# Fused HGRN2 and short-convolution block: split-precision matmuls, Winograd column pairs and PE-paced deferred work

A Trainium2 kernel in Tile, reviewed for correctness before it was run.

## The reference

~~~python
import jax, jax.numpy as jnp
from jax import lax
import numpy as np
D_MODEL = 1024
BATCH = 1
SEQ = 1024
DEPTH = 1
CHUNK = 64
D_MIX = D_MODEL
D_HGRN = D_MIX // 2
D_CONV = D_MIX - D_HGRN
HGRN_HEAD_DIM = 128
HGRN_HEADS = D_HGRN // HGRN_HEAD_DIM
CONV_WIDTH = 3
CONV_GROUPS = 8
EPS = 1e-6
IN_COLS = 4 * D_HGRN + 4 * D_CONV
kernel_name = "hgrn2_shortconv_parallel_hybrid"
def rmsnorm(x, g):
    xf = x.astype(jnp.float32)
    y = xf * lax.rsqrt(jnp.mean(xf * xf, axis=-1, keepdims=True) + EPS)
    return (y * g.astype(jnp.float32)).astype(x.dtype)
def grouped_rmsnorm(x, g, n_groups):
    bsz, s, w = x.shape
    xf = x.astype(jnp.float32).reshape(bsz, s, n_groups, w // n_groups)
    y = xf * lax.rsqrt(jnp.mean(xf * xf, axis=-1, keepdims=True) + EPS)
    return (y.reshape(bsz, s, w) * g.astype(jnp.float32)).astype(x.dtype)
def hgrn2_chunkwise(q, log_f, k, v):
    bsz, s, h, dk = q.shape
    dv = v.shape[-1]
    nc = s // CHUNK
    def split(t):
        return t.reshape(bsz, nc, CHUNK, h, t.shape[-1]).transpose(0, 3, 1, 2, 4)
    q, log_f, k, v = (split(t).astype(jnp.float32) for t in (q, log_f, k, v))
    b = jnp.cumsum(log_f, axis=3)
    g = b[..., -1:, :]
    q_dec = q * jnp.exp(b)
    k_inv = k * jnp.exp(-b)
    k_end = k * jnp.exp(g - b)
    causal = jnp.tril(jnp.ones((CHUNK, CHUNK), dtype=bool))
    scores = jnp.einsum('bhnck,bhnsk->bhncs', q_dec, k_inv)
    scores = jnp.where(causal, scores, 0.0)
    o_intra = jnp.einsum('bhncs,bhnsv->bhncv', scores, v)
    chunk_update = jnp.einsum('bhnsk,bhnsv->bhnkv', k_end, v)
    chunk_decay = jnp.exp(g[..., 0, :])
    def step(state, inp):
        dec, upd = inp
        return dec[..., None] * state + upd, state
    s0 = jnp.zeros((bsz, h, dk, dv), jnp.float32)
    _, s_before = lax.scan(step, s0, (jnp.moveaxis(chunk_decay, 2, 0),
                                      jnp.moveaxis(chunk_update, 2, 0)))
    s_before = jnp.moveaxis(s_before, 0, 2)
    o_inter = jnp.einsum('bhnck,bhnkv->bhncv', q_dec, s_before)
    o = o_intra + o_inter
    return o.transpose(0, 2, 3, 1, 4).reshape(bsz, s, h, dv)
def causal_depthwise_conv(u, w):
    c = u.shape[-1]
    return lax.conv_general_dilated(
        u, w.astype(u.dtype)[:, None, :], window_strides=(1,),
        padding=[(CONV_WIDTH - 1, 0)],
        dimension_numbers=('NWC', 'WIO', 'NWC'), feature_group_count=c)
def setup_inputs(seed: int = 0) -> dict:
    key = jax.random.key(seed)
    ks = jax.random.split(key, 9)
    f32 = jnp.float32
    x = jax.random.normal(ks[0], (BATCH, SEQ, D_MODEL), f32)
    norm_gain = 1.0 + 0.02 * jax.random.normal(ks[1], (DEPTH, D_MODEL), f32)
    w_in = jax.random.normal(ks[2], (DEPTH, D_MODEL, IN_COLS), f32) * D_MODEL ** -0.5
    lb_logits = 1.0 + 0.1 * jax.random.normal(ks[3], (DEPTH + 1, D_HGRN), f32)
    conv_w = jax.random.normal(ks[4], (DEPTH, CONV_WIDTH, D_CONV), f32) * CONV_WIDTH ** -0.5
    hgrn_norm_gain = 1.0 + 0.02 * jax.random.normal(ks[5], (DEPTH, D_HGRN), f32)
    conv_norm_gain = 1.0 + 0.02 * jax.random.normal(ks[6], (DEPTH, D_CONV), f32)
    w_out = jax.random.normal(ks[7], (DEPTH, D_MIX, D_MODEL), f32) * D_MIX ** -0.5
    final_norm_gain = 1.0 + 0.02 * jax.random.normal(ks[8], (D_MODEL,), f32)
    return {"x": x, "norm_gain": norm_gain, "w_in": w_in, "lb_logits": lb_logits,
            "conv_w": conv_w, "hgrn_norm_gain": hgrn_norm_gain,
            "conv_norm_gain": conv_norm_gain, "w_out": w_out,
            "final_norm_gain": final_norm_gain}
def reference(x, norm_gain, w_in, lb_logits, conv_w, hgrn_norm_gain,
              conv_norm_gain, w_out, final_norm_gain):
    bsz, s, _ = x.shape
    lower_bounds = jnp.cumsum(jax.nn.softmax(lb_logits.astype(jnp.float32), axis=0), axis=0)
    splits = [D_HGRN, 2 * D_HGRN, 3 * D_HGRN, 4 * D_HGRN,
              4 * D_HGRN + D_CONV, 4 * D_HGRN + 2 * D_CONV, 4 * D_HGRN + 3 * D_CONV]
    for l in range(DEPTH):
        h = rmsnorm(x, norm_gain[l])
        proj = jnp.einsum('bsd,dc->bsc', h, w_in[l])
        q, f_logit, i_in, z_a, u, gate_b, gate_c, z_b = jnp.split(proj, splits, axis=-1)
        lb = lower_bounds[l]
        f = lb + (1.0 - lb) * jax.nn.sigmoid(f_logit.astype(jnp.float32))
        log_f = jnp.log(f)
        k = 1.0 - f
        hs = (bsz, s, HGRN_HEADS, HGRN_HEAD_DIM)
        o_a = hgrn2_chunkwise(q.reshape(hs), log_f.reshape(hs), k.reshape(hs), i_in.reshape(hs))
        o_a = grouped_rmsnorm(o_a.reshape(bsz, s, D_HGRN).astype(x.dtype),
                              hgrn_norm_gain[l], HGRN_HEADS)
        o_a = o_a * jax.nn.silu(z_a)
        y_b = gate_b * causal_depthwise_conv(gate_c * u, conv_w[l])
        o_b = grouped_rmsnorm(y_b, conv_norm_gain[l], CONV_GROUPS) * jax.nn.silu(z_b)
        mixed = jnp.concatenate([o_a, o_b], axis=-1)
        x = x + jnp.einsum('bsc,cd->bsd', mixed, w_out[l])
    return rmsnorm(x, final_norm_gain)
_drawn_inputs = setup_inputs
def setup_inputs(seed=0):
    import zlib
    import numpy as np
    out = dict(_drawn_inputs(seed))
    spreads = {}
    factors = {}
    for name, (base, spread) in spreads.items():
        noise = np.random.default_rng([zlib.crc32(name.encode()), seed]).standard_normal(out[name].shape)
        drawn = base * np.exp(spread * noise) if base else spread * noise
        out[name] = __import__('jax').numpy.asarray(drawn.astype(out[name].dtype))
    for name, factor in factors.items():
        out[name] = (out[name] * factor).astype(out[name].dtype)
    return out
~~~

## The kernel

A first version; none has passed the check yet.

The kernel computes the whole hybrid block on one core. Value columns are computed directly in three float32r passes, and the other projections use a seven-product Winograd scheme over token and feature halves. A `Stream` object counts matmuls and releases deferred work (row normalisation, recurrence steps, group norms) at chosen points of the PE order, so that PE stays busy. Row statistics of the first token half come from row-major loads of `x`, and those of the second half come from a ones-matmul.

~~~python
import heapq
from contextlib import ExitStack
import concourse.bass as bass
import concourse.tile as tile
from concourse import mybir
from concourse.masks import make_identity
from concourse._compat import with_exitstack
F32 = mybir.dt.float32
F32R = mybir.dt.float32r
I32 = mybir.dt.int32
AF = mybir.ActivationFunctionType
ALU = mybir.AluOpType
PSUM = bass.MemoryType.PSUM
P = 128
D = 1024
S = 1024
NK = D // P
NT = S // P
W = 512
NH = 4
CH = 64
EPS = 1e-6
NWARM = 8
STEP = 18
NLAG = 24
AHEAD = 200
TLAG = 6
C_NG, C_HLB, C_CW, C_CG, C_HG = 0, 8, 16, 28, 32
NCOL = 36
A11, A12, A22, S1, S2, S3, S4 = range(7)
class Stream:
    def __init__(self, nc):
        self.T, self.n, self.heap, self.seq = nc.tensor, 0, [], 0
    def mm(self, *args, **kw):
        self.T.matmul(*args, **kw)
        self.n += 1
        if self.heap and self.heap[0][0] <= self.n:
            heapq.heappop(self.heap)[2]()
    def later(self, delay, fn):
        heapq.heappush(self.heap, (self.n + delay, self.seq, fn))
        self.seq += 1
    def flush(self):
        while self.heap:
            heapq.heappop(self.heap)[2]()
@with_exitstack
def hybrid_block(ctx: ExitStack, tc: tile.TileContext, xT, x, wv, wpair, wout, cols, fgain, out):
    nc = tc.nc
    A, V, G, T = nc.scalar, nc.vector, nc.gpsimd, nc.tensor
    const = ctx.enter_context(tc.tile_pool(name="const", bufs=1))
    hip = ctx.enter_context(tc.tile_pool(name="hip", bufs=5))
    lop = ctx.enter_context(tc.tile_pool(name="lop", bufs=5))
    rawp = ctx.enter_context(tc.tile_pool(name="rawp", bufs=4))
    tpool = ctx.enter_context(tc.tile_pool(name="tpool", bufs=3))
    tmp = ctx.enter_context(tc.tile_pool(name="tmp", bufs=11))
    qk = ctx.enter_context(tc.tile_pool(name="qk", bufs=2))
    sm = ctx.enter_context(tc.tile_pool(name="sm", bufs=2))
    dram = ctx.enter_context(tc.tile_pool(name="dram", bufs=2, space=bass.MemoryType.DRAM))
    psa = ctx.enter_context(tc.tile_pool(name="psa", bufs=1, space=PSUM))
    psb = ctx.enter_context(tc.tile_pool(name="psb", bufs=4, space=PSUM))
    ctx.enter_context(tc.manual_schedule(engines={mybir.EngineType.PE, mybir.EngineType.SP}))
    pe = Stream(nc)
    def t512(name):
        return tmp.tile([P, W], F32, tag="tmp", name=name)
    def bank_a(i, name):
        return psa.tile([P, W], F32, tag=f"ps{i}", name=name)
    def f32(ap):
        return ap.bitcast(F32)
    XH = const.tile([P, 7, 4, W], F32R, name="XH")
    XL = const.tile([P, 7, 4, W], F32R, name="XL")
    rst = const.tile([P, NT], F32, name="rst")
    vo = const.tile([P, NT, W], F32, name="vo")
    mb = const.tile([P, 4, S], F32, name="mb")
    col = const.tile([P, NCOL], F32, name="col")
    epsc = const.tile([P, 1], F32, name="epsc")
    ones = const.tile([P, 1], F32, name="ones")
    fz = const.tile([P, 2, W], F32, name="fz")
    rstart = const.tile([P, 2, W], F32, name="rstart")
    ident = const.tile([P, P], F32, name="ident")
    pa = [bank_a(t, f"pv{t}") for t in range(4)]
    V.memset(rstart, 0.0)
    V.memset(epsc, EPS)
    V.memset(ones, 1.0)
    for _ in range(NWARM):
        T.matmul(pa[3][:, :P], rstart[:, 0, :P], rstart[:, 0, :P], start=True, stop=True)
    make_identity(nc, ident)
    x0 = {}
    def x_at(hf, k):
        return x0[k] if hf == 0 else mb[:, k % 4, (k // 4) * W:(k // 4 + 1) * W]
    def v_parts(hf, k):
        b = ((S2, S1), (S3, S4))[hf][k // 4]
        return XH[:, b, k % 4, :], XL[:, b, k % 4, :]
    wvs = {}
    def split(hi, lo, src, eng=V):
        A.copy(hi, src)
        eng.tensor_tensor(lo, src, f32(hi), op=ALU.subtract)
    def load_wv(k):
        if k < 4:
            hi, lo = XH[:, A22, k, :], XL[:, A22, k, :]
        else:
            hi = hip.tile([P, W], F32R, tag="hi", name=f"wvh{k}")
            lo = lop.tile([P, W], F32R, tag="lo", name=f"wvl{k}")
        raw = rawp.tile([P, W], F32, tag="raw", name=f"wv{k}")
        nc.sync.dma_start(raw, wv[k])
        split(hi, lo, raw)
        wvs[k] = hi, lo
    sqacc = []
    def load_x(hf, k):
        if hf == 0:
            x0[k] = t512(f"x0_{k}")
        at = x_at(hf, k)
        hi, lo = v_parts(hf, k)
        g = col[:, C_NG + k:C_NG + k + 1]
        nc.sync.dma_start(at, xT[k, :, hf * W:(hf + 1) * W])
        if hf == 0 and k == 0:
            nc.sync.dma_start(col, cols)
        A.activation(hi, at, AF.Copy, scale=g)
        V.scalar_tensor_tensor(lo, at, g, f32(hi), op0=ALU.mult, op1=ALU.subtract)
        if hf == 1:
            sq = qk.tile([P, W], F32, tag="kh" if k == 0 else "qh", name=f"sx{k}")
            A.activation(sq, at, AF.Square)
            if k == 0:
                sqacc.append(sq)
            else:
                G.tensor_tensor(sqacc[0], sqacc[0], sq, op=ALU.add)
    ssx = const.tile([P, 4], F32, name="ssx")
    def row_sum(t):
        xr = vo[:, 2 * t:2 * t + 2, :]
        nc.sync.dma_start(xr, x[t * P:(t + 1) * P, :].rearrange("p (a c) -> p a c", c=W))
        A.activation(xr, xr, AF.Square, accum_out=ssx[:, t:t + 1])
    def stats(hf):
        src = ssx
        if hf == 1:
            src = psb.tile([P, 4], F32, tag="ps", name="pst")
            for t in range(4):
                T.matmul(src[:, t:t + 1], sqacc[0][:, t * P:(t + 1) * P], ones, start=True, stop=True)
        r = rst[:, 4 * hf:4 * hf + 4]
        with tc.high_priority(AHEAD):
            A.activation(r, src, AF.Sqrt, bias=epsc, scale=1.0 / D)
            V.reciprocal(r, r)
    def normalise(hf):
        pr = psb.tile([P, W], F32, tag="ps", name=f"pr{hf}")
        for t in range(4):
            T.transpose(pr[:, t * P:(t + 1) * P], rst[:, 4 * hf + t:4 * hf + t + 1].to_broadcast([P, P]), ident)
        for k in (0, 4, 1, 5, 2, 6, 3, 7):
            at = x_at(hf, k)
            with tc.high_priority(AHEAD):
                V.scalar_tensor_tensor(at, at, col[:, C_NG + k:C_NG + k + 1], pr, op0=ALU.mult, op1=ALU.mult)
    def split_a(b, eng):
        for k in range(4):
            at = x_at(*{A11: (0, k), A12: (0, k + 4), A22: (1, k + 4)}[b])
            split(XH[:, b, k, :], XL[:, b, k, :], at, eng)
    def x_sums(which, eng=V):
        for k in range(4):
            a11, a12, a21, a22 = x_at(0, k), x_at(0, k + 4), x_at(1, k), x_at(1, k + 4)
            a, b, op, to, place = {
                S1: (a21, a22, ALU.add, a22, S1), S3: (a11, a21, ALU.subtract, a21, S3),
                S2: (a22, a11, ALU.subtract, a11, S2), S4: (a12, a11, ALU.subtract, a12, S4)}[which]
            if which == S3:
                V.tensor_tensor(to, a, b, op=op)
            else:
                eng.tensor_tensor(to, a, b, op=op)
                split(XH[:, place, k, :], XL[:, place, k, :], to)
    def split_s3():
        for k in range(4):
            split(XH[:, S3, k, :], XL[:, S3, k, :], x_at(1, k))
    def v_mms(hf, tiles, k):
        xh, xl = v_parts(hf, k)
        wh, wl = wvs[k]
        for t, p_ in enumerate(tiles):
            c = slice(t * P, (t + 1) * P)
            pe.mm(p_, xh[:, c], wh, start=(k == 0), stop=False)
            pe.mm(p_, xh[:, c], wl, start=False, stop=False)
            pe.mm(p_, xl[:, c], wh, start=False, stop=(k == NK - 1))
    def v_out(hf, tiles):
        for t, p_ in enumerate(tiles):
            A.activation(vo[:, 4 * hf + t, :], p_, AF.Copy, scale=rst[:, 4 * hf + t:4 * hf + t + 1])
    pe.later(7 * 12 + 6, lambda: normalise(0))
    for k in range(NK):
        load_wv(k)
        load_x(0, k)
        if 2 <= k < 6:
            row_sum(k - 2)
        v_mms(0, pa, k)
    stats(0)
    for k in range(NK):
        load_x(1, k)
    pe.later(28, lambda: stats(1))
    pe.later(36, lambda: normalise(1))
    pb = [psb.tile([P, W], F32, tag="ps", name=f"pv{t}") for t in range(4, 7)]
    mask = const.tile([P, P], F32, name="mask")
    G.memset(mask, 1.0)
    G.affine_select(out=mask, in_=mask, pattern=[[1, P]], compare_op=ALU.is_ge, fill=0.0, base=0,
                    channel_multiplier=-1)
    bones = const.tile([P, 2], F32, name="bones")
    G.memset(bones, 0.0)
    G.memset(bones[0:64, 0:1], 1.0 / 64)
    G.memset(bones[64:128, 1:2], 1.0 / 64)
    G.memset(fz, 0.0)
    NS = 3
    scbuf = [const.tile([P, P], F32, name=f"sc{i}") for i in range(NS)]
    for s_ in scbuf:
        G.memset(s_, 0.0)
    lbt = const.tile([P, 4, NH], F32, name="lbt")
    l0, l1 = col[:, C_HLB:C_HLB + NH], col[:, C_HLB + NH:C_HLB + 2 * NH]
    V.tensor_tensor(lbt[:, 0], l0, l1, op=ALU.max)
    V.tensor_tensor(lbt[:, 1], l0, lbt[:, 0], op=ALU.subtract)
    V.tensor_tensor(lbt[:, 2], l1, lbt[:, 0], op=ALU.subtract)
    ex = const.tile([P, 2, NH], F32, name="ex")
    A.activation(ex, lbt[:, 1:3], AF.Exp)
    V.tensor_tensor(lbt[:, 3], ex[:, 0], ex[:, 1], op=ALU.add)
    V.reciprocal(lbt[:, 3], lbt[:, 3])
    lb = const.tile([P, NH], F32, name="lb")
    V.tensor_tensor(lb, ex[:, 0], lbt[:, 3], op=ALU.mult)
    oml = const.tile([P, NH], F32, name="oml")
    V.tensor_scalar(oml, lb, -1.0, 1.0, op0=ALU.mult, op1=ALU.add)
    noml = const.tile([P, NH], F32, name="noml")
    V.tensor_scalar(noml, oml, -1.0, None, op0=ALU.mult)
    npair = wpair.shape[0]
    wops = {}
    def prep(n):
        b = {}
        for name, i in (("b11", 0), ("b12", 1), ("b21", 3), ("b22", 2)):
            b[name] = rawp.tile([P, W], F32, tag="raw", name=f"{name}_{n}")
            nc.sync.dma_start(b[name], wpair[n, i])
        ops = {}
        def part(name, src):
            hi = hip.tile([P, W], F32R, tag="hi", name=f"h{name}_{n}")
            lo = lop.tile([P, W], F32R, tag="lo", name=f"l{name}_{n}")
            split(hi, lo, src)
            ops[name] = hi, lo
        def diff(name, a, b_, eng):
            t = tpool.tile([P, W], F32, tag="t", name=f"{name}_{n}")
            eng.tensor_tensor(t, a, b_, op=ALU.subtract)
            return t
        part("B11", b["b11"])
        t1 = diff("t1", b["b12"], b["b11"], G)
        part("T1", t1)
        part("B21", b["b21"])
        t2 = diff("t2", b["b22"], t1, V)
        part("T2", t2)
        part("B22", b["b22"])
        t4 = diff("t4", b["b21"], t2, G)
        part("T4", t4)
        part("T3", diff("t3", b["b22"], b["b12"], V))
        wops[n] = ops
    def product(ps, a, w, first):
        wh_, wl_ = w
        more = {} if first else {"skip_group_check": True}
        for k in range(4):
            c = slice(k * P, (k + 1) * P)
            pe.mm(ps, wh_[:, c], XH[:, a, k, :], start=(first and k == 0), stop=False, **more)
            pe.mm(ps, wh_[:, c], XL[:, a, k, :], start=False, stop=False, **more)
            pe.mm(ps, wl_[:, c], XH[:, a, k, :], start=False, stop=(k == 3), **more)
    free = [0, 1, 2, 3]
    def pair(n, c11, c12, c22, c21, mid=None):
        ops = wops.pop(n)
        ib, id_, ia, ie = free
        free[:] = [ia, id_, ie, ib]
        def keep(name, ps):
            t = t512(f"{name}_{n}")
            A.copy(t, ps)
            return t
        b = bank_a(ib, f"pb_{n}")
        product(b, A11, ops["B11"], True)
        m1 = keep("m1", b)
        d = bank_a(id_, f"pd_{n}")
        product(d, S1, ops["T1"], True)
        m5 = keep("m5", d)
        a = bank_a(ia, f"pa_{n}")
        product(a, A12, ops["B21"], True)
        c11(a, m1)
        if n + 1 < npair:
            prep(n + 1)
        elif mid is not None:
            mid()
        product(b, S2, ops["T2"], False)
        u2 = keep("u2", b)
        product(d, S4, ops["B22"], False)
        c12(d, u2)
        e = bank_a(ie, f"pe_{n}")
        product(e, A22, ops["T4"], True)
        m4 = keep("m4", e)
        product(b, S3, ops["T3"], False)
        c22(b, m5)
        c21(b, m4)
    def add(out_, ps, t):
        V.tensor_tensor(out_, ps, t, op=ALU.add)
    def head(h, n):
        gates = [None, None]
        gts = sm.tile([P, NT, 2], F32, tag="gt", name=f"gt{h}")
        qhs = [qk.tile([P, W], F32, tag="qh", name=f"qh{h}_{hf}") for hf in range(2)]
        lbc, omc, nomc = lb[:, h:h + 1], oml[:, h:h + 1], noml[:, h:h + 1]
        def forget(hf):
            def on(ps, t):
                nm = f"{h}_{hf}"
                s_ = t512(f"f{nm}")
                add(s_, ps, t)
                A.activation(s_, s_, AF.Sigmoid)
                sv, fv, rv = [v.rearrange("p (a c) -> p a c", c=CH) for v in (s_, fz[:, hf], rstart[:, hf])]
                A.activation(rv[:, :, 0], sv[:, :, 0], AF.Identity, scale=omc, bias=lbc)
                A.activation(fv[:, :, 1:], sv[:, :, 1:], AF.Identity, scale=omc, bias=lbc)
                kh = qk.tile([P, W], F32, tag="kh", name=f"kh{nm}")
                A.activation(kh, s_, AF.Identity, scale=nomc, bias=omc)
                e = t512(f"e{nm}")
                V.tensor_tensor_scan(e, fz[:, hf], rstart[:, hf], 0.0, op0=ALU.mult, op1=ALU.add)
                ei = t512(f"ei{nm}")
                for c0 in range(0, W, W // 4):
                    V.reciprocal(ei[:, c0:c0 + W // 4], e[:, c0:c0 + W // 4])
                ev = e.rearrange("p (a b c) -> p a b c", b=2, c=CH)
                eiv = ei.rearrange("p (a b c) -> p a b c", b=2, c=CH)
                gt = gts[:, 4 * hf:4 * hf + 4]
                A.copy(gt, ev[:, :, :, CH - 1])
                G.tensor_tensor(kh, kh, ei, op=ALU.mult)
                khv = kh.rearrange("p (a b c) -> p a b c", b=2, c=CH)
                G.tensor_tensor(khv[:, :, 0, :], khv[:, :, 0, :], gt[:, :, 0:1].to_broadcast([P, 4, CH]), op=ALU.mult)
                G.tensor_tensor(ev[:, :, 0, :], ev[:, :, 0, :], eiv[:, :, 0, CH - 1:CH].to_broadcast([P, 4, CH]),
                                op=ALU.mult)
                gates[hf] = kh, e
            return on
        def query(hf):
            def on(ps, t):
                add(qhs[hf], ps, t)
            return on
        pair(n, forget(0), query(0), query(1), forget(1))
        for hf in range(2):
            V.tensor_tensor(qhs[hf], qhs[hf], gates[hf][1], op=ALU.mult)
        gg = sm.tile([P, NT - 1], F32, tag="gg", name=f"gg{h}")
        V.tensor_tensor(gg, gts[:, 0:NT - 1, 1], gts[:, 1:NT, 0], op=ALU.mult)
        kts, states, decayed = {}, {}, {}
        def scores(pr):
            hf, a = divmod(pr, 4)
            n_ = f"{h}_{pr}"
            kp, qp = gates[hf][0][:, a * P:(a + 1) * P], qhs[hf][:, a * P:(a + 1) * P]
            psc = psb.tile([P, 2, P], F32, tag="ps", name=f"psc{n_}")
            T.matmul(psc[:, 0], kp, qp, start=True, stop=True)
            T.transpose(psc[:, 1], kp, ident)
            kts[pr] = sm.tile([P, P], F32, tag="kt", name=f"kt{n_}", bufs=3)
            A.copy(kts[pr], psc[:, 1])
            V.copy_predicated(scbuf[(h * NT + pr) % NS], mask.bitcast(I32), psc[:, 0])
        def combine(pr):
            hf, a = divmod(pr, 4)
            n_ = f"{h}_{pr}"
            qp = qhs[hf][:, a * P:(a + 1) * P]
            vp = vo[:, pr, h * P:(h + 1) * P]
            sc, state = scbuf[(h * NT + pr) % NS], states.get(pr)
            po = psb.tile([P, 2, P], F32, tag="ps", name=f"po{n_}")
            if pr < NT - 1:
                T.matmul(po[:, 1], kts[pr], vp, start=True, stop=True)
            if state is not None:
                T.matmul(po[:, 0], qp, state, start=True, stop=False)
            T.matmul(po[:, 0], sc, vp, start=(state is None), stop=True)
            if pr < NT - 1:
                st = sm.tile([P, P], F32, tag="state", name=f"st{n_}")
                g = gg[:, pr:pr + 1]
                with tc.high_priority(AHEAD):
                    if state is None:
                        V.tensor_scalar(st, po[:, 1], g, None, op0=ALU.mult)
                    else:
                        V.scalar_tensor_tensor(st, po[:, 1], g, decayed[pr], op0=ALU.mult, op1=ALU.add)
                states[pr + 1] = st
                if pr < NT - 2:
                    decayed[pr + 1] = sm.tile([P, P], F32, tag="dec", name=f"dec{n_}")
                    A.activation(decayed[pr + 1], st, AF.Copy, scale=gg[:, pr + 1:pr + 2])
            A.copy(vp, po[:, 0])
            sq = sm.tile([P, P], F32, tag="sq", name=f"sq{n_}", bufs=1)
            A.activation(sq, po[:, 0], AF.Square, accum_out=ssa[:, h, pr:pr + 1])
            if pr < NT - 1:
                pe.later(STEP, lambda: combine(pr + 1))
                if pr < NT - 2:
                    pe.later(1, lambda: scores(pr + 2))
            else:
                head_norm(h)
        pe.later(12, lambda: scores(0))
        pe.later(12 + STEP // 2, lambda: scores(1))
        pe.later(12 + STEP, lambda: combine(0))
    ssa = const.tile([P, NH, NT], F32, name="ssa")
    def head_norm(h):
        s = ssa[:, h, :]
        A.activation(s, s, AF.Sqrt, bias=epsc, scale=1.0 / P)
        V.reciprocal(s, s)
        for hf in range(2):
            ov = vo[:, 4 * hf:4 * hf + 4, h * P:(h + 1) * P]
            G.tensor_tensor(ov, ov, s[:, 4 * hf:4 * hf + 4].unsqueeze(2).to_broadcast([P, 4, P]), op=ALU.mult)
    def conv_y(j, hf):
        return mb[:, j, hf * W:(hf + 1) * W]
    def conv_in(j, n):
        cw = [col[:, C_CW + 3 * j + i:C_CW + 3 * j + i + 1] for i in range(3)]
        us = [t512(f"us{j}_{hf}") for hf in range(2)]
        def conv(hf):
            y, cu = conv_y(j, hf), us[hf]
            A.activation(y, cu, AF.Copy, scale=cw[2])
            for i in (1, 2):
                V.scalar_tensor_tensor(y[:, i:], cu[:, :W - i], cw[2 - i], y[:, i:], op0=ALU.mult, op1=ALU.add)
                if hf == 1:
                    V.scalar_tensor_tensor(y[:, :i], us[0][:, W - i:], cw[2 - i], y[:, :i], op0=ALU.mult, op1=ALU.add)
        c1 = t512(f"c{j}_1")
        def on_c0(ps, t):
            c0 = t512(f"c{j}_0")
            add(c0, ps, t)
            V.tensor_tensor(us[0], us[0], c0, op=ALU.mult)
            conv(0)
        def on_u1(ps, t):
            add(us[1], ps, t)
            V.tensor_tensor(us[1], us[1], c1, op=ALU.mult)
        pair(n, lambda ps, t: add(us[0], ps, t), on_c0, lambda ps, t: add(c1, ps, t), on_u1)
        conv(1)
    def conv_out(j, n):
        cg = col[:, C_CG + j:C_CG + j + 1]
        def norm(hf, sq):
            pss = psb.tile([P, 2, 4], F32, tag="ps", name=f"pss{j}_{hf}")
            for t in range(4):
                T.matmul(pss[:, :, t], sq[:, t * P:(t + 1) * P], bones, start=True, stop=True)
            r2 = sm.tile([P, 2, 4], F32, tag="r2", name=f"r2{j}_{hf}")
            A.activation(r2, pss, AF.Sqrt, bias=epsc, scale=1.0)
            V.reciprocal(r2, r2)
            rows = dram.tile([2, 4, P], F32, tag="rows", name=f"rows{j}_{hf}")
            nc.sync.dma_start(rows.rearrange("g t p -> p (g t)"), r2.rearrange("p g t -> p (g t)"))
            rs2 = t512(f"rs2{j}_{hf}")
            for g in range(2):
                nc.sync.dma_start(rs2[g * 64:(g + 1) * 64, :],
                                  rows[g].rearrange("t p -> (t p)").partition_broadcast(64))
            y = conv_y(j, hf)
            V.scalar_tensor_tensor(y, y, cg, rs2, op0=ALU.mult, op1=ALU.mult)
        def on_b(hf):
            def on(ps, t):
                nm = f"{j}_{hf}"
                y = conv_y(j, hf)
                b = t512(f"b{nm}")
                add(b, ps, t)
                V.tensor_tensor(y, y, b, op=ALU.mult)
                A.activation(b, y, AF.Square)
                pe.later(NLAG, lambda: norm(hf, b))
            return on
        def on_z(hf):
            def on(ps, t):
                nm = f"{j}_{hf}"
                y = conv_y(j, hf)
                z = t512(f"z{nm}")
                add(z, ps, t)
                sg = t512(f"sg{nm}")
                A.activation(sg, z, AF.Sigmoid)
                G.tensor_tensor(z, z, sg, op=ALU.mult)
                zs[hf] = z
                if hf == 0:
                    G.tensor_tensor(y, y, z, op=ALU.mult)
            return on
        zs = [None, None]
        def on_b1(ps, t):
            on_b(1)(ps, t)
            y = conv_y(j, 1)
            G.tensor_tensor(y, y, zs[1], op=ALU.mult)
        pair(n, on_b(0), on_z(0), on_z(1), on_b1)
    place = {4: (A11, 0), 5: (A11, 2), 6: (A12, 0), 7: (A12, 2), 0: (S2, 0), 1: (S2, 2), 2: (S1, 0), 3: (S1, 2)}
    def mixed(part, k, hf):
        b, u = place[k]
        return part[:, b, u + hf, :]
    def conv_split():
        for k in range(4, 8):
            for hf in range(2):
                hi = mixed(XH, k, hf)
                A.copy(hi, conv_y(k - 4, hf))
                V.tensor_tensor(mixed(XL, k, hf), conv_y(k - 4, hf), f32(hi), op=ALU.subtract)
    def gate_a(i, n, mid=None):
        todo = []
        def on(j, hf):
            def on_(ps, t):
                z = t512(f"za{j}_{hf}")
                sg = t512(f"sga{j}_{hf}")
                add(z, ps, t)
                A.activation(sg, z, AF.Sigmoid)
                G.tensor_tensor(z, z, sg, op=ALU.mult)
                def channels():
                    pt = psb.tile([P, W], F32, tag="ps", name=f"pt{j}_{hf}")
                    for t_ in range(4):
                        T.transpose(pt[:, t_ * P:(t_ + 1) * P], vo[:, 4 * hf + t_, j * P:(j + 1) * P], ident)
                    V.scalar_tensor_tensor(z, pt, col[:, C_HG + j:C_HG + j + 1], z, op0=ALU.mult, op1=ALU.mult)
                    todo.append((j, hf, z))
                pe.later(1, channels)
            return on_
        pair(n, on(2 * i, 0), on(2 * i + 1, 0), on(2 * i + 1, 1), on(2 * i, 1), mid)
        return todo
    def a_split(todo):
        for j, hf, z in todo:
            hi = mixed(XH, j, hf)
            A.copy(hi, z)
            V.tensor_tensor(mixed(XL, j, hf), z, f32(hi), op=ALU.subtract)
    p7 = bank_a(3, "pv7")
    v_out(0, pa)
    tiles = pb + [p7]
    for k in range(NK):
        v_mms(1, tiles, k)
        if k == 0:
            prep(0)
            split_a(A11, V)
        if k == 2:
            split_a(A12, G)
        if k == 3:
            split_a(A22, G)
            x_sums(S1)
            x_sums(S3)
    v_out(1, tiles)
    x_sums(S2)
    x_sums(S4, G)
    split_s3()
    wo = {}
    OUT_ORDER = [4, 5, 6, 7, 0, 1, 2, 3]
    def load_out(n, k):
        i = OUT_ORDER.index(k)
        if n == 1:
            hi, lo = [part[:, (S3, A22)[i // 4], i % 4, :] for part in (XH, XL)]
        elif i >= 5:
            hi, lo = [part[:, S4, i - 5, :] for part in (XH, XL)]
        else:
            hi = hip.tile([P, W], F32R, tag="hi", name=f"woh{k}")
            lo = lop.tile([P, W], F32R, tag="lo", name=f"wol{k}")
        raw = rawp.tile([P, W], F32, tag="raw", name=f"wo{n}_{k}")
        nc.sync.dma_start(raw, wout[n, k])
        split(hi, lo, raw)
        wo[n, k] = hi, lo
    for h in range(NH):
        head(h, 3 * h)
        conv_in(h, 3 * h + 1)
        conv_out(h, 3 * h + 2)
    first = gate_a(0, 12)
    def mid():
        conv_split()
        a_split(first)
        for k in OUT_ORDER[:5]:
            load_out(0, k)
    second = gate_a(1, 13, mid)
    for k in OUT_ORDER[5:]:
        load_out(0, k)
    ssr = const.tile([P, 2, NT], F32, name="ssr")
    rf = const.tile([P, NT], F32, name="rf")
    groups = [[0, 1]] + [[t] for t in range(2, NT)]
    jobs = [(0, g) for g in groups] + [(1, [t]) for t in range(NT)]
    xres, r0, r1 = {}, {}, {}
    ssl = const.tile([P, 1], F32, name="ssl")
    def out_mms(ps, slots, n, ks, c0=0, c1=W):
        for k in ks:
            hi, lo = wo[n, k]
            wh, wl = hi[:, c0:c1], lo[:, c0:c1]
            for p_, t in zip(ps, slots):
                p_ = p_[:, c0:c1]
                c = slice(t % 4 * P, (t % 4 + 1) * P)
                xh, xl = mixed(XH, k, t // 4)[:, c], mixed(XL, k, t // 4)[:, c]
                pe.mm(p_, xh, wh, start=(k == OUT_ORDER[0]), stop=False)
                pe.mm(p_, xh, wl, start=False, stop=False)
                pe.mm(p_, xl, wh, start=False, stop=(k == OUT_ORDER[-1]))
    def residual(i):
        if i < len(jobs):
            n, g = jobs[i]
            for t in g:
                xres[n, t] = t512(f"xo{n}_{t}")
                nc.sync.dma_start(xres[n, t], x[t * P:(t + 1) * P, n * W:(n + 1) * W])
    residual(0)
    residual(1)
    gf = [tpool.tile([P, W], F32, tag="t", name=f"gf{n}") for n in range(2)]
    for n in range(2):
        nc.sync.dma_start(gf[n], fgain[n * W:(n + 1) * W].partition_broadcast(P))
    for i, (n, g) in enumerate(jobs):
        last = i == len(jobs) - 1
        for c0, c1 in [(0, W // 2), (W // 2, W)] if last else [(0, W)]:
            ps = []
            for t in g:
                ps.append(bank_a(free[0], f"po{n}_{t}_{c0}"))
                free.append(free.pop(0))
            if i == 0:
                out_mms(ps, g, n, OUT_ORDER[:6])
                pe.flush()
                a_split(second)
                for k in range(NK):
                    load_out(1, OUT_ORDER[k])
                out_mms(ps, g, n, OUT_ORDER[6:])
            else:
                out_mms(ps, g, n, OUT_ORDER, c0, c1)
            for t, po in zip(g, ps):
                xr = xres[n, t]
                if c0 == 0:
                    if n == 0:
                        r0[t] = vo[:, t, :]
                    else:
                        r1[t] = t512(f"r1_{t}")
                r = (r0 if n == 0 else r1)[t][:, c0:c1]
                V.tensor_tensor(r, po[:, c0:c1], xr[:, c0:c1], op=ALU.add)
                A.activation(xr[:, c0:c1], r, AF.Square, accum_out=ssr[:, n, t:t + 1] if c0 == 0 else ssl)
                if n == 0:
                    G.tensor_tensor(r, r, gf[0], op=ALU.mult)
                elif last:
                    V.tensor_tensor(r, r, gf[1][:, c0:c1], op=ALU.mult)
        residual(i + 2)
        if n == 0:
            continue
        t = g[0]
        rc, ot = rf[:, t:t + 1], out[t * P:(t + 1) * P, :]
        y0, y1 = t512(f"y0_{t}"), t512(f"y1_{t}")
        V.tensor_tensor(rc, ssr[:, 0, t:t + 1], ssr[:, 1, t:t + 1], op=ALU.add)
        if last:
            V.tensor_scalar(rc, rc, 1.0 / D, EPS, op0=ALU.mult, op1=ALU.add)
            A.activation(rc, ssl, AF.Sqrt, bias=rc, scale=1.0 / D)
            V.reciprocal(rc, rc)
            V.tensor_scalar(y0, r0[t], rc, None, op0=ALU.mult)
            nc.sync.dma_start(ot[:, :W], y0)
            A.activation(y1[:, :W // 2], r1[t][:, :W // 2], AF.Copy, scale=rc)
            V.tensor_scalar(y1[:, W // 2:], r1[t][:, W // 2:], rc, None, op0=ALU.mult)
            nc.sync.dma_start(ot[:, W:], y1)
        else:
            A.activation(rc, rc, AF.Sqrt, bias=epsc, scale=1.0 / D)
            V.reciprocal(rc, rc)
            V.scalar_tensor_tensor(y1, r1[t], rc, gf[1], op0=ALU.mult, op1=ALU.mult)
            A.activation(y0, r0[t], AF.Copy, scale=rc)
            nc.sync.dma_start(ot[:, :W], y0)
            nc.sync.dma_start(ot[:, W:], y1)
    pe.flush()
_OUT_SHAPE = (1, S, D)
def _pack(inputs):
    import numpy as np
    x = np.asarray(inputs["x"])[0]
    w = np.asarray(inputs["w_in"])[0]
    wo = np.asarray(inputs["w_out"])[0]
    def blocks(c0, c1):
        def one(half, c):
            return w[half * W:(half + 1) * W, c:c + P].reshape(4, P, P).transpose(1, 0, 2).reshape(P, W)
        return np.stack([one(0, c0), one(0, c1), one(1, c1), one(1, c0)])
    pairs = []
    for h in range(NH):
        pairs.append((W + h * P, h * P))
        pairs.append((4 * W + h * P, 6 * W + h * P))
        pairs.append((5 * W + h * P, 7 * W + h * P))
    pairs += [(3 * W, 3 * W + P), (3 * W + 2 * P, 3 * W + 3 * P)]
    lb = np.asarray(inputs["lb_logits"]).reshape(2, NH, P).transpose(2, 0, 1).reshape(P, 2 * NH)
    cw = np.asarray(inputs["conv_w"])[0].reshape(3, 4, P).transpose(2, 1, 0).reshape(P, 12)
    ng = np.asarray(inputs["norm_gain"])[0].reshape(NK, P).T
    cg = np.asarray(inputs["conv_norm_gain"])[0].reshape(4, P).T
    hg = np.asarray(inputs["hgrn_norm_gain"])[0].reshape(4, P).T
    c = np.ascontiguousarray
    return {
        "xT": c(x.T.reshape(NK, P, S)),
        "x": c(x),
        "wv": c(w[:, 2 * W:3 * W].reshape(NK, P, W)),
        "wpair": c(np.stack([blocks(*p) for p in pairs])),
        "wout": c(np.stack([wo[:, :W].reshape(NK, P, W), wo[:, W:].reshape(NK, P, W)])),
        "cols": c(np.concatenate([ng, lb, cw, cg, hg], axis=1)),
        "fgain": c(np.asarray(inputs["final_norm_gain"])),
    }
def kernel(**inputs):
    import concourse.bacc as bacc
    from concourse.bass_utils import run_bass_kernel_spmd
    arrays = _pack(inputs)
    nc = bacc.Bacc("TRN2", target_bir_lowering=False, num_devices=1, dynamic_dma_scratch_size=256)
    args = [nc.dram_tensor(k, a.shape, mybir.dt.from_np(a.dtype), kind="ExternalInput").ap()
            for k, a in arrays.items()]
    out = nc.dram_tensor("out", (S, D), F32, kind="ExternalOutput").ap()
    with tile.TileContext(nc, schedule_with_timeline_sim=True) as tc:
        hybrid_block(tc, *args, out)
    r = run_bass_kernel_spmd(nc, [arrays], core_ids=[0])
    return r.results[0]["out"].reshape(_OUT_SHAPE)
~~~

## The check

The check is the build for the chip, then a run in the instruction-level simulator with its race detector on. The run must end, and the outputs must be finite and agree with the reference within bounds. The ways it can end:

A. it passes
B. a data race: two accesses to the same memory (SBUF, PSUM or DRAM) that nothing orders, a PSUM bank conflict among them
C. a semaphore race: a wait that different increments can meet, or an increment or clear that is not ordered with a wait and can change what the wait sees
D. deadlock or hang: instructions wait on each other for ever, whether the build finds the cycle, the simulator stops, or the run times out
E. NaN or inf turns up in an output or on the way
F. wrong values: finite, but they differ from the reference by more than the check allows
G. a read of memory that was never written or still holds another tile's data, or an access out of bounds
H. the build refuses the kernel: no space, an operand or instruction that the hardware rules do not allow, or a check of the builder such as low-precision accumulation
I. the chip stops the program with an error

## The review, before the run

**PE-paced callbacks, row statistics (least trust).** `rst` has one producer, `stats(hf)`. Its readers are `normalise(hf)` and `v_out(hf, ...)`. PE runs in code order, and dependencies follow the order in which instructions are issued, so `stats` must be issued before `normalise`.

- Half 1: `pe.later(28, lambda: stats(1))` and `pe.later(36, lambda: normalise(1))` are registered at `pe.n = 96`. They fire at 124 and 132, in the right order.
- Half 0: `pe.later(7 * 12 + 6, lambda: normalise(0))` is registered at `pe.n = 0`, because the `NWARM` matmuls bypass `pe.mm`. It is therefore due at 90.
- Each `v_mms(0, pa, k)` issues 4 tiles × 3 = 12 calls of `pe.mm`. Trip k=7 covers counts 85 to 96, so `normalise(0)` runs inside the loop, after the sixth matmul of that trip.
- `stats(0)` is called only after the loop ends, at count 96.

The four transposes of `rst[:, 4 * hf + t:4 * hf + t + 1].to_broadcast([P, P])` are thus issued before any write of `rst[:, 0:4]`. Nothing else initialises `rst`; the opening memsets cover `rstart`, `epsc` and `ones`.

The row sums are not the obstacle: `row_sum` is issued on trips 2 to 5. What is missing is the Sqrt and reciprocal. `tc.high_priority(AHEAD)` cannot help, because the later write of `rst` is ordered after the earlier read. If the build lets this through, `pr0` is NaN and `normalise(0)` multiplies all eight `x0` tiles by it. A11, A12, S2, S3 and S4 are then poisoned.

**SBUF space.** The const pool is about 158,976 B per partition. hip and lop add 20,480, rawp 8,192, tpool 6,144, tmp 22,528, qk 8,192 and sm 4,352. The total is about 228,864 of 229,376 B, and the scratch is cut to 256. It is very tight but appears to fit.

**PSUM.** Four `psa` tags plus four `psb` slots make eight banks. `pv7` reuses bank 3 and is first written after `v_out(0, pa)` is issued. In psb, `pr0` and `pv4` to `pv6` take four slots; `pst` waits for `pr0`, and `pr1` waits for `pst`. No cycle was found.

**Accumulation.** The Trainium skill's PSUM page says that a start matmul clears the written bits of the whole bank. In `pair`, bank b receives P1, P6 and P7 with one start, and bank d receives P5 and P3 with one start. No other group opens there. In `combine`, `po[:, 1]` is finished before the `po[:, 0]` group starts. This is safe.

**Winograd algebra.** C11 = P1+P2, C12 = U2+P5+P3, C22 = U3+P5, and C21 = U3 plus the product with the negated T4. The in-place sums S1, S3, S2, S4 read each operand before overwriting it. The block order in `_pack` matches the indices in `prep`.

**Weight slots.** Seven hi/lo parts per pair pass through five slots, written in the order in which PE consumes them. prep(0) takes the fifth slot and then those freed by wv4 to wv7. Raw tiles are freed by splits and differences that lead back to earlier PE work. SP order does not close a cycle.

**XH/XL reuse.** S2 and S1 hold half 0 of `x`, S3 and S4 hold half 1, and A22 holds wv0 to wv3. `split_a(A22, G)` is issued after k=3 of half 1, the last read of those weights. This is safe.

**Recurrence.** `gg` joins the second-chunk decay of one pair to the first-chunk decay of the next, which matches how `kh` and `e` are rescaled. The mask keeps query ≥ key, and `scbuf` is zeroed before `copy_predicated`. With a lower bound near 0.5, a decay over 64 steps stays near 5e-20 at worst, and its reciprocal is finite in fp32.

**Residual doubt.** The strided DRAM write of `rows` and the small SBUF margin could be refused by the build. The early read of `rst` could also surface as a build complaint, a scheduling cycle or a NaN.

A 4%, B 2%, C 1%, D 7%, E 15%, F 3%, G 58%, H 9%, I 1%.

Forecast: G.

## The result

The version produced NaN or inf.

~~~text
NonfiniteError: pr0_291 has 65536 nan elements, 100%
~~~

## The repair

A later version passed the same check. Against the failing version:

~~~diff
--- before.py
+++ after.py
@@ -22,12 +22,16 @@
 EPS = 1e-6
 NWARM = 8
 STEP = 18
-NLAG = 24
+NLAG = 40
 AHEAD = 200
 TLAG = 6
 C_NG, C_HLB, C_CW, C_CG, C_HG = 0, 8, 16, 28, 32
 NCOL = 36
 A11, A12, A22, S1, S2, S3, S4 = range(7)
+OPERAND = {"M1": (A11, "B11"), "M2": (A12, "B21"), "M3": (S4, "B22"), "M4": (A22, "T4"), "M5": (S1, "T1"),
+           "M6": (S2, "T2"), "M7": (S3, "T3")}
+ORDER = ["M1", "M5", "M2", "M6", "M3", "M4", "M7"]
+ORDER0 = ["M1", "M2", "M5", "M4", "M6", "M3", "M7"]
 class Stream:
     def __init__(self, nc):
         self.T, self.n, self.heap, self.seq = nc.tensor, 0, [], 0
@@ -51,7 +55,7 @@
     lop = ctx.enter_context(tc.tile_pool(name="lop", bufs=5))
     rawp = ctx.enter_context(tc.tile_pool(name="rawp", bufs=4))
     tpool = ctx.enter_context(tc.tile_pool(name="tpool", bufs=3))
-    tmp = ctx.enter_context(tc.tile_pool(name="tmp", bufs=11))
+    tmp = ctx.enter_context(tc.tile_pool(name="tmp", bufs=8))
     qk = ctx.enter_context(tc.tile_pool(name="qk", bufs=2))
     sm = ctx.enter_context(tc.tile_pool(name="sm", bufs=2))
     dram = ctx.enter_context(tc.tile_pool(name="dram", bufs=2, space=bass.MemoryType.DRAM))
@@ -59,8 +63,9 @@
     psb = ctx.enter_context(tc.tile_pool(name="psb", bufs=4, space=PSUM))
     ctx.enter_context(tc.manual_schedule(engines={mybir.EngineType.PE, mybir.EngineType.SP}))
     pe = Stream(nc)
-    def t512(name):
-        return tmp.tile([P, W], F32, tag="tmp", name=name)
+    BUFS = {"tmp": 8, "keep": 4, "cn": 3}
+    def t512(name, tag="tmp"):
+        return tmp.tile([P, W], F32, tag=tag, name=name, bufs=BUFS[tag])
     def bank_a(i, name):
         return psa.tile([P, W], F32, tag=f"ps{i}", name=name)
     def f32(ap):
@@ -73,15 +78,14 @@
     col = const.tile([P, NCOL], F32, name="col")
     epsc = const.tile([P, 1], F32, name="epsc")
     ones = const.tile([P, 1], F32, name="ones")
-    fz = const.tile([P, 2, W], F32, name="fz")
-    rstart = const.tile([P, 2, W], F32, name="rstart")
+    zeros = const.tile([P, 1], F32, name="zeros")
     ident = const.tile([P, P], F32, name="ident")
     pa = [bank_a(t, f"pv{t}") for t in range(4)]
-    V.memset(rstart, 0.0)
+    V.memset(zeros, 0.0)
     V.memset(epsc, EPS)
     V.memset(ones, 1.0)
     for _ in range(NWARM):
-        T.matmul(pa[3][:, :P], rstart[:, 0, :P], rstart[:, 0, :P], start=True, stop=True)
+        T.matmul(pa[3][:, :P], zeros.to_broadcast([P, P]), zeros.to_broadcast([P, P]), start=True, stop=True)
     make_identity(nc, ident)
     x0 = {}
     def x_at(hf, k):
@@ -104,6 +108,7 @@
         split(hi, lo, raw)
         wvs[k] = hi, lo
     sqacc = []
+    V_ORDER = [range(NK), [4, 5, 6, 7, 0, 1, 2, 3]]
     def load_x(hf, k):
         if hf == 0:
             x0[k] = t512(f"x0_{k}")
@@ -116,12 +121,14 @@
         A.activation(hi, at, AF.Copy, scale=g)
         V.scalar_tensor_tensor(lo, at, g, f32(hi), op0=ALU.mult, op1=ALU.subtract)
         if hf == 1:
-            sq = qk.tile([P, W], F32, tag="kh" if k == 0 else "qh", name=f"sx{k}")
-            A.activation(sq, at, AF.Square)
-            if k == 0:
-                sqacc.append(sq)
-            else:
-                G.tensor_tensor(sqacc[0], sqacc[0], sq, op=ALU.add)
+            i = V_ORDER[1].index(k)
+            sq = t512(f"sx{k}", "cn" if i < 3 else "keep") if i < 7 else qk.tile([P, W], F32, tag="kh", name="sx")
+            with tc.high_priority(AHEAD):
+                A.activation(sq, at, AF.Square)
+                if i == 0:
+                    sqacc.append(sq)
+                else:
+                    G.tensor_tensor(sqacc[0], sqacc[0], sq, op=ALU.add)
     ssx = const.tile([P, 4], F32, name="ssx")
     def row_sum(t):
         xr = vo[:, 2 * t:2 * t + 2, :]
@@ -145,47 +152,43 @@
             at = x_at(hf, k)
             with tc.high_priority(AHEAD):
                 V.scalar_tensor_tensor(at, at, col[:, C_NG + k:C_NG + k + 1], pr, op0=ALU.mult, op1=ALU.mult)
-    def split_a(b, eng):
-        for k in range(4):
+    def split_a(b, eng, ks=range(4)):
+        for k in ks:
             at = x_at(*{A11: (0, k), A12: (0, k + 4), A22: (1, k + 4)}[b])
             split(XH[:, b, k, :], XL[:, b, k, :], at, eng)
-    def x_sums(which, eng=V):
-        for k in range(4):
-            a11, a12, a21, a22 = x_at(0, k), x_at(0, k + 4), x_at(1, k), x_at(1, k + 4)
-            a, b, op, to, place = {
-                S1: (a21, a22, ALU.add, a22, S1), S3: (a11, a21, ALU.subtract, a21, S3),
-                S2: (a22, a11, ALU.subtract, a11, S2), S4: (a12, a11, ALU.subtract, a12, S4)}[which]
-            if which == S3:
-                V.tensor_tensor(to, a, b, op=op)
-            else:
-                eng.tensor_tensor(to, a, b, op=op)
-                split(XH[:, place, k, :], XL[:, place, k, :], to)
-    def split_s3():
-        for k in range(4):
-            split(XH[:, S3, k, :], XL[:, S3, k, :], x_at(1, k))
+    SUMS = {S3: ((0, 0), (0, 0), (1, 0), ALU.subtract), S1: ((1, 0), (1, 0), (1, 4), ALU.add),
+            S2: ((1, 4), (1, 4), (0, 0), ALU.subtract), S4: ((0, 4), (0, 4), (1, 4), ALU.subtract)}
+    def x_sum(which, k, eng):
+        (h0, k0), (h1, k1), (h2, k2), op = SUMS[which]
+        eng.tensor_tensor(x_at(h0, k + k0), x_at(h1, k + k1), x_at(h2, k + k2), op=op)
+    def split_sum(which, k):
+        h0, k0 = SUMS[which][0]
+        split(XH[:, which, k, :], XL[:, which, k, :], x_at(h0, k + k0))
     def v_mms(hf, tiles, k):
         xh, xl = v_parts(hf, k)
         wh, wl = wvs[k]
         for t, p_ in enumerate(tiles):
             c = slice(t * P, (t + 1) * P)
-            pe.mm(p_, xh[:, c], wh, start=(k == 0), stop=False)
+            pe.mm(p_, xh[:, c], wh, start=(k == V_ORDER[hf][0]), stop=False)
             pe.mm(p_, xh[:, c], wl, start=False, stop=False)
-            pe.mm(p_, xl[:, c], wh, start=False, stop=(k == NK - 1))
+            pe.mm(p_, xl[:, c], wh, start=False, stop=(k == V_ORDER[hf][-1]))
     def v_out(hf, tiles):
         for t, p_ in enumerate(tiles):
-            A.activation(vo[:, 4 * hf + t, :], p_, AF.Copy, scale=rst[:, 4 * hf + t:4 * hf + t + 1])
+            with tc.high_priority(AHEAD):
+                A.activation(vo[:, 4 * hf + t, :], p_, AF.Copy, scale=rst[:, 4 * hf + t:4 * hf + t + 1])
     pe.later(7 * 12 + 6, lambda: normalise(0))
     for k in range(NK):
         load_wv(k)
         load_x(0, k)
         if 2 <= k < 6:
             row_sum(k - 2)
+        if k == NK - 1:
+            stats(0)
         v_mms(0, pa, k)
-    stats(0)
-    for k in range(NK):
+    for k in V_ORDER[1]:
         load_x(1, k)
-    pe.later(28, lambda: stats(1))
-    pe.later(36, lambda: normalise(1))
+    pe.later(34, lambda: stats(1))
+    pe.later(47, lambda: normalise(1))
     pb = [psb.tile([P, W], F32, tag="ps", name=f"pv{t}") for t in range(4, 7)]
     mask = const.tile([P, P], F32, name="mask")
     G.memset(mask, 1.0)
@@ -195,7 +198,6 @@
     G.memset(bones, 0.0)
     G.memset(bones[0:64, 0:1], 1.0 / 64)
     G.memset(bones[64:128, 1:2], 1.0 / 64)
-    G.memset(fz, 0.0)
     NS = 3
     scbuf = [const.tile([P, P], F32, name=f"sc{i}") for i in range(NS)]
     for s_ in scbuf:
@@ -232,16 +234,18 @@
             t = tpool.tile([P, W], F32, tag="t", name=f"{name}_{n}")
             eng.tensor_tensor(t, a, b_, op=ALU.subtract)
             return t
-        part("B11", b["b11"])
-        t1 = diff("t1", b["b12"], b["b11"], G)
-        part("T1", t1)
-        part("B21", b["b21"])
-        t2 = diff("t2", b["b22"], t1, V)
-        part("T2", t2)
-        part("B22", b["b22"])
-        t4 = diff("t4", b["b21"], t2, G)
-        part("T4", t4)
-        part("T3", diff("t3", b["b22"], b["b12"], V))
+        t = {}
+        def operand(name):
+            if name not in t:
+                t[name] = {
+                    "T1": lambda: diff("t1", b["b12"], b["b11"], G),
+                    "T2": lambda: diff("t2", b["b22"], operand("T1"), V),
+                    "T3": lambda: diff("t3", b["b22"], b["b12"], V),
+                    "T4": lambda: diff("t4", b["b21"], operand("T2"), G),
+                }.get(name, lambda: b[name.lower()])()
+            return t[name]
+        for step in ORDER0 if n == 0 else ORDER:
+            part(OPERAND[step][1], operand(OPERAND[step][1]))
         wops[n] = ops
     def product(ps, a, w, first):
         wh_, wl_ = w
@@ -251,38 +255,37 @@
             pe.mm(ps, wh_[:, c], XH[:, a, k, :], start=(first and k == 0), stop=False, **more)
             pe.mm(ps, wh_[:, c], XL[:, a, k, :], start=False, stop=False, **more)
             pe.mm(ps, wl_[:, c], XH[:, a, k, :], start=False, stop=(k == 3), **more)
-    free = [0, 1, 2, 3]
+    free = [1, 2, 3, 0]
     def pair(n, c11, c12, c22, c21, mid=None):
         ops = wops.pop(n)
         ib, id_, ia, ie = free
         free[:] = [ia, id_, ie, ib]
         def keep(name, ps):
-            t = t512(f"{name}_{n}")
-            A.copy(t, ps)
+            t = t512(f"{name}_{n}", "keep")
+            with tc.high_priority(AHEAD):
+                A.copy(t, ps)
             return t
-        b = bank_a(ib, f"pb_{n}")
-        product(b, A11, ops["B11"], True)
-        m1 = keep("m1", b)
-        d = bank_a(id_, f"pd_{n}")
-        product(d, S1, ops["T1"], True)
-        m5 = keep("m5", d)
-        a = bank_a(ia, f"pa_{n}")
-        product(a, A12, ops["B21"], True)
-        c11(a, m1)
-        if n + 1 < npair:
-            prep(n + 1)
-        elif mid is not None:
-            mid()
-        product(b, S2, ops["T2"], False)
-        u2 = keep("u2", b)
-        product(d, S4, ops["B22"], False)
-        c12(d, u2)
-        e = bank_a(ie, f"pe_{n}")
-        product(e, A22, ops["T4"], True)
-        m4 = keep("m4", e)
-        product(b, S3, ops["T3"], False)
-        c22(b, m5)
-        c21(b, m4)
+        banks = {key: bank_a(i, f"p{key}_{n}") for key, i in (("b", ib), ("d", id_), ("a", ia), ("e", ie))}
+        kept = {}
+        for i, step in enumerate(ORDER0 if n == 0 else ORDER):
+            key, first, name = {"M1": ("b", True, "m1"), "M2": ("a", True, None), "M3": ("d", False, None),
+                                "M4": ("e", True, "m4"), "M5": ("d", True, "m5"), "M6": ("b", False, "u2"),
+                                "M7": ("b", False, None)}[step]
+            ps = banks[key]
+            product(ps, OPERAND[step][0], ops[OPERAND[step][1]], first)
+            if name is not None:
+                kept[name] = keep(name, ps)
+            if step == "M2":
+                c11(ps, kept["m1"])
+            elif step == "M3":
+                c12(ps, kept["u2"])
+            elif step == "M7":
+                c22(ps, kept["m5"])
+                c21(ps, kept["m4"])
+            if i == 2 and n + 1 < npair:
+                prep(n + 1)
+            if step == "M6" and mid is not None:
+                mid()
     def add(out_, ps, t):
         V.tensor_tensor(out_, ps, t, op=ALU.add)
     def head(h, n):
@@ -296,13 +299,13 @@
                 s_ = t512(f"f{nm}")
                 add(s_, ps, t)
                 A.activation(s_, s_, AF.Sigmoid)
-                sv, fv, rv = [v.rearrange("p (a c) -> p a c", c=CH) for v in (s_, fz[:, hf], rstart[:, hf])]
-                A.activation(rv[:, :, 0], sv[:, :, 0], AF.Identity, scale=omc, bias=lbc)
-                A.activation(fv[:, :, 1:], sv[:, :, 1:], AF.Identity, scale=omc, bias=lbc)
                 kh = qk.tile([P, W], F32, tag="kh", name=f"kh{nm}")
                 A.activation(kh, s_, AF.Identity, scale=nomc, bias=omc)
+                A.activation(s_, s_, AF.Identity, scale=omc, bias=lbc)
                 e = t512(f"e{nm}")
-                V.tensor_tensor_scan(e, fz[:, hf], rstart[:, hf], 0.0, op0=ALU.mult, op1=ALU.add)
+                for c0 in range(0, W, CH):
+                    V.tensor_tensor_scan(e[:, c0:c0 + CH], s_[:, c0:c0 + CH], zeros.to_broadcast([P, CH]), 1.0, op0=ALU.mult,
+                                         op1=ALU.add)
                 ei = t512(f"ei{nm}")
                 for c0 in range(0, W, W // 4):
                     V.reciprocal(ei[:, c0:c0 + W // 4], e[:, c0:c0 + W // 4])
@@ -335,8 +338,9 @@
             T.matmul(psc[:, 0], kp, qp, start=True, stop=True)
             T.transpose(psc[:, 1], kp, ident)
             kts[pr] = sm.tile([P, P], F32, tag="kt", name=f"kt{n_}", bufs=3)
-            A.copy(kts[pr], psc[:, 1])
-            V.copy_predicated(scbuf[(h * NT + pr) % NS], mask.bitcast(I32), psc[:, 0])
+            with tc.high_priority(AHEAD):
+                A.copy(kts[pr], psc[:, 1])
+                V.copy_predicated(scbuf[(h * NT + pr) % NS], mask.bitcast(I32), psc[:, 0])
         def combine(pr):
             hf, a = divmod(pr, 4)
             n_ = f"{h}_{pr}"
@@ -365,14 +369,14 @@
             sq = sm.tile([P, P], F32, tag="sq", name=f"sq{n_}", bufs=1)
             A.activation(sq, po[:, 0], AF.Square, accum_out=ssa[:, h, pr:pr + 1])
             if pr < NT - 1:
-                pe.later(STEP, lambda: combine(pr + 1))
+                pe.later(STEP if pr else STEP + 8, lambda: combine(pr + 1))
                 if pr < NT - 2:
                     pe.later(1, lambda: scores(pr + 2))
             else:
                 head_norm(h)
-        pe.later(12, lambda: scores(0))
-        pe.later(12 + STEP // 2, lambda: scores(1))
-        pe.later(12 + STEP, lambda: combine(0))
+        pe.later(20, lambda: scores(0))
+        pe.later(30, lambda: scores(1))
+        pe.later(50, lambda: combine(0))
     ssa = const.tile([P, NH, NT], F32, name="ssa")
     def head_norm(h):
         s = ssa[:, h, :]
@@ -415,7 +419,7 @@
             V.reciprocal(r2, r2)
             rows = dram.tile([2, 4, P], F32, tag="rows", name=f"rows{j}_{hf}")
             nc.sync.dma_start(rows.rearrange("g t p -> p (g t)"), r2.rearrange("p g t -> p (g t)"))
-            rs2 = t512(f"rs2{j}_{hf}")
+            rs2 = t512(f"rs2{j}_{hf}", "cn")
             for g in range(2):
                 nc.sync.dma_start(rs2[g * 64:(g + 1) * 64, :],
                                   rows[g].rearrange("t p -> (t p)").partition_broadcast(64))
@@ -425,7 +429,7 @@
             def on(ps, t):
                 nm = f"{j}_{hf}"
                 y = conv_y(j, hf)
-                b = t512(f"b{nm}")
+                b = t512(f"b{nm}", "cn")
                 add(b, ps, t)
                 V.tensor_tensor(y, y, b, op=ALU.mult)
                 A.activation(b, y, AF.Square)
@@ -465,7 +469,7 @@
         def on(j, hf):
             def on_(ps, t):
                 z = t512(f"za{j}_{hf}")
-                sg = t512(f"sga{j}_{hf}")
+                sg = qk.tile([P, W], F32, tag="kh", name=f"sga{j}_{hf}")
                 add(z, ps, t)
                 A.activation(sg, z, AF.Sigmoid)
                 G.tensor_tensor(z, z, sg, op=ALU.mult)
@@ -484,24 +488,31 @@
             hi = mixed(XH, j, hf)
             A.copy(hi, z)
             V.tensor_tensor(mixed(XL, j, hf), z, f32(hi), op=ALU.subtract)
-    p7 = bank_a(3, "pv7")
+    p7 = bank_a(0, "pv7")
     v_out(0, pa)
     tiles = pb + [p7]
-    for k in range(NK):
+    for i, k in enumerate(V_ORDER[1]):
         v_mms(1, tiles, k)
-        if k == 0:
+        if i == 0:
             prep(0)
             split_a(A11, V)
-        if k == 2:
+        if i == 2:
             split_a(A12, G)
-        if k == 3:
-            split_a(A22, G)
-            x_sums(S1)
-            x_sums(S3)
+        if i == 3:
+            for k_ in range(4):
+                x_sum(S3, k_, V)
+                x_sum(S1, k_, V)
+                split_sum(S1, k_)
+        if i >= 4:
+            split_a(A22, G, [k])
     v_out(1, tiles)
-    x_sums(S2)
-    x_sums(S4, G)
-    split_s3()
+    for k in range(4):
+        x_sum(S2, k, V)
+        split_sum(S2, k)
+        x_sum(S4, k, G)
+        split_sum(S4, k)
+    for k in range(4):
+        split_sum(S3, k)
     wo = {}
     OUT_ORDER = [4, 5, 6, 7, 0, 1, 2, 3]
     def load_out(n, k):
@@ -593,7 +604,7 @@
             continue
         t = g[0]
         rc, ot = rf[:, t:t + 1], out[t * P:(t + 1) * P, :]
-        y0, y1 = t512(f"y0_{t}"), t512(f"y1_{t}")
+        y0, y1 = t512(f"y0_{t}", "keep"), t512(f"y1_{t}", "keep")
         V.tensor_tensor(rc, ssr[:, 0, t:t + 1], ssr[:, 1, t:t + 1], op=ALU.add)
         if last:
             V.tensor_scalar(rc, rc, 1.0 / D, EPS, op0=ALU.mult, op1=ALU.add)
~~~

## Which parts matter

Each of these was run through the same check:

- only the part of the repair at lines 25 to 63 (from `NLAG = 24`) of the failing version: produced NaN or inf, as before
- the repair without its part at lines 338 to 418 (from `A.copy(kts[pr], psc[:, 1])`) of the failing version: passed the check

## Why

**The fault.** The deferred `normalise(0)` is issued before `stats(0)`, the only code that writes `rst[:, 0:4]`.

`pe.later(7 * 12 + 6, lambda: normalise(0))` is registered while `pe.n` is 0, because the `NWARM` matmuls call `T.matmul` directly and are not counted. It is due at 90.

Each `v_mms(0, pa, k)` makes 4 tiles × 3 = 12 calls of `pe.mm`. Trips k=0 to 6 bring the count to 84, and trip k=7 covers 85 to 96. The callback therefore runs inside trip k=7, after its sixth matmul. `stats(0)` stands after the loop, at count 96.

In code order, the four transposes of `rst[:, 4 * hf + t:4 * hf + t + 1].to_broadcast([P, P])` come first. The Sqrt and reciprocal that fill those columns come second. A dependency tracker that follows issue order sees a read and then a write, so it can only hold the write behind the read. `tc.high_priority(AHEAD)` cannot reverse that.

**The message.** No earlier line writes `rst`, so the simulator supplies its NaN fill. Each transpose takes one column broadcast to 128×128, so its whole input is NaN and so is its whole output. Four transposes fill 4 × 128 × 128 = 65,536 elements, which is all of the [128, 512] tile `pr0`. The tool reports exactly that: `pr0_291 has 65536 nan elements, 100%`. The count means all four columns were bad, as expected when none had been written.

`ssx` is not the missing piece. Its four `row_sum` calls are issued on trips 2 to 5, before the callback.

**What removes it.** The repair deletes the call after the loop and adds `if k == NK - 1:` with `stats(0)` ahead of `v_mms(0, pa, k)`. The write of `rst[:, 0:4]` is now issued at count 84 and the callback still fires at 90. The transposes become true readers of a written tile and wait for the reciprocal. This is a cure, not a silenced check. Moving only this call is a small repair for this read (not run by itself). A due count of 97 to 108 would also put the callback behind `stats(0)`, in the second-half matmuls, and still ahead of `split_a(A11, V)`, which needs the normalised tiles (not run).

**What the runs of parts show.**
- Only lines 25 to 63 of the repair were applied: `NLAG`, the `ORDER` tables, the smaller `tmp` pool and the tagged `t512`. The result was NaN or inf as before, so those lines do not cure it.
- The repair was run without lines 338 to 418: the priority in `scores`, the `STEP + 8` and 20/30/50 delays, and the `"cn"` tag on `rs2`. It passed, so those lines are not needed.

**Lines with no visible part in it.** None of the following writes `rst[:, 0:4]` or moves its first reader:
- the product order in `pair` and `prep`;
- the new order of the second half;
- the rewritten sums;
- the 64-column scans;
- the changed second-half delays. `stats(1)` already preceded `normalise(1)`, at 28 against 36.

Dropping `fz` and `rstart` frees 2 × 4,096 B. That equals the four extra 2,048 B slots when 11 `tmp` tiles become 8 + 4 + 3. This is space accounting, not the cure.

**Not settled.** No run isolates the move of `stats(0)`. Whether the failing version holds a further fault behind this one is not shown, since the run stopped at `pr0`. Which of the other parts serve speed only is not shown either.

## On a chip

Yes, by the code: the transposes are ordered before the write of `rst[:, 0:4]`, so `normalise(0)` would scale the first half of `x` by whatever those SBUF bytes held, which would most likely give wrong output with no error raised. What unwritten SBUF contains on a chip is not shown here.

## The review in hindsight

The review found the cause exactly: registration at `pe.n = 0`, due at 90, trip k=7 covering 85 to 96, and `stats(0)` only at 96. It even wrote "If the build lets this through, `pr0` is NaN", which is the tool's message. Yet it gave G 58% and E 15%.

The weak step was the last one, from cause to symptom. It judged it most likely that a read of a never-written tile would be refused as such, and named a NaN only as one of the other ways the read could surface. `rst` is a tile of its own in the `const` pool with `bufs=1`, so no earlier tile's data was there. Here the transposes carried the simulator's NaN fill from those bytes into `pr0`, and the objection names that result tile. `pr0` is the first tile written from `rst`. The review's own sentence about `pr0` pointed to E.

The checks it closed as safe (PSUM banks, weight slots, the order of half 1) were not contradicted by the run. The run stopped too early to confirm the later ones.

## What to carry to other kernels

When work is deferred to a counter, work out the exact count at which each callback fires and compare it with the place in the code where its inputs are produced; a producer after the loop is too late for a callback due inside the loop. Priority hints do not turn a read issued before a write into a read after it. When a PE transpose reads an SBUF tile before its first write and the tile has no earlier owner, as here, expect the read to show up in the simulator as NaN in the transpose's result. Compare the NaN count with the shape of that result to see which outputs were touched.
